# A change to a kernel

A Trainium2 kernel in raw Bass. Each change is traced through the code before it is run; then its result is given, and at the end why.

## The inputs

From the reference program:

~~~python
D_MODEL = 1024
BATCH = 1
SEQ = 1024
DEPTH = 1
N_META = 16
GLA_WIDTH = D_MODEL // 2
GLA_HEADS = 4
GLA_DV = GLA_WIDTH // GLA_HEADS
GLA_DK = GLA_DV // 2
GLA_QK = GLA_HEADS * GLA_DK
GATE_RANK = 16
GATE_NORM = 16.0
CHUNK = 64
SUB = 16
CONV_CH = D_MODEL - GLA_WIDTH
CONV_K = 3
D_FF = 4 * D_MODEL
EPS = 1e-6
PROJ_SIZES = (GLA_QK, GLA_QK, GLA_WIDTH, GLA_WIDTH, GATE_RANK, CONV_CH, CONV_CH, CONV_CH)
PROJ_WIDTH = 2 * GLA_QK + 2 * GLA_WIDTH + GATE_RANK + 3 * CONV_CH
_first_inputs = first_inputs
_narrow_inputs = first_inputs
HEAD_DIM = 64
W_FOX = (D_MODEL * 3 // 8) // HEAD_DIM * HEAD_DIM
N_HEADS_FOX = W_FOX // HEAD_DIM
CONV_CH_2 = D_MODEL // 4
W_DIL = D_MODEL - W_FOX - CONV_CH_2
N_HEADS_DIL = W_DIL // HEAD_DIM
DILATION_PAIRS = ((128, 1), (512, 4), (2048, 16))
CONV_K_2 = 31
FFN_CONV_K = 3
D_FF_2 = ((8 * D_MODEL // 3 + 127) // 128) * 128
Q_BLOCK = 128
OFF_QA = 0
OFF_KA = OFF_QA + W_FOX
OFF_VA = OFF_KA + W_FOX
OFF_FA = OFF_VA + W_FOX
def setup_inputs(seed=0):
    out = dict(first_inputs(seed))
    for name, value in second_inputs(seed + 1).items():
        if name != "x":
            out[name + "_2"] = value
    for name, value in third_inputs(seed + 2).items():
        if name != "x":
            out[name + "_3"] = value
    return out
def setup_inputs(seed=0):
    import zlib
    import numpy as np
    out = dict(_drawn_inputs(seed))
    spreads = {}
    factors = {'norm1_pre_3': 3.638, 'norm1_post_3': 3.91, 'b_pool_3': 3.636}
    for name, (base, spread) in spreads.items():
        noise = np.random.default_rng([zlib.crc32(name.encode()), seed]).standard_normal(out[name].shape)
        drawn = base * np.exp(spread * noise) if base else spread * noise
        out[name] = jnp.asarray(drawn.astype(out[name].dtype))
    for name, factor in factors.items():
        out[name] = (out[name] * factor).astype(out[name].dtype)
    return out
~~~

## The kernel

This version passes the check below. Parts that the changes do not touch are left out, as marked.

~~~python
from contextlib import ExitStack
import numpy as np
import concourse.bass as bass
from concourse import mybir
F = mybir.dt.float32
R = mybir.dt.float32r
BF = mybir.dt.bfloat16
U8 = mybir.dt.uint8
ALU = mybir.AluOpType
ACT = mybir.ActivationFunctionType
AX = mybir.AxisListType
MUL, ADD, SUB, MAX, MIN = ALU.mult, ALU.add, ALU.subtract, ALU.max, ALU.min
P = 128
S = 1024
NMETA = 16
EPS = 1e-6
# ... lines 17 to 23 stand in the diff
COLS = {}
def _columns():
    at = 0
    for name, n in (("norm_mix", 8), ("norm_mlp", 8), ("norm_final", 8), ("b_gate", 2), ("gla_norm", 1),
# ... lines 28 to 35 left out
class Count:
    def __init__(self, sem, step=1):
        self.sem, self.step, self.n, self.at = sem, step, 0, {}
    def inc(self, *names):
        self.n += self.step
        for name in names:
            assert self.at.get(name, self.n) == self.n, name
            self.at[name] = self.n
        return self.sem, self.step
    def __call__(self, name):
        return self.sem, self.at[name]
    def now(self):
        return self.sem, self.n
# ... lines 49 to 51 left out
    def wait_ge(self, sem, value):
        if value > self.passed.get(sem.name, 0):
            self.passed[sem.name] = value
            self.e.wait_ge(sem, value)
# ... lines 56 to 66 left out
def half(hf):
    return slice(512 * hf, 512 * hf + 512)
def blk(c):
    return slice(P * c, P * c + P)
def stream(d):
# ... lines 72 to 74 left out
    def mlp(up, dn, name_up, name_dn, sizes, pairs=False, aux=(), aux_at=()):
        first = [sum(sizes[:g]) for g in range(len(sizes))]
        done = [0]
# ... lines 78 to 140 left out
    w, lo = (2 * LEVELS[li], LEVELS[li]) if li < 7 else (2, li - 7)
    return ap.rearrange("p (n w) -> p n w", w=w)[:, :, lo:lo + max(1, w // 2)]
DUN = [(br, t_, u) for br in range(3) for t_ in range(3) for u in range(8)]
DSEQ = []
# ... lines 145 to 148 left out
FUN = [(t_, qd) for t_ in range(3) for qd in (1, 0)]
# ... lines 150 to 169 left out
SIZES2 = [2] + [4] * 5
FIRST2 = [sum(SIZES2[:g]) for g in range(6)]
def build(nc, d, out):
    ctx = ExitStack()
    with ctx:
        def sem(name):
            return ctx.enter_context(nc.semaphore(name))
        base = -(-nc.sbuf_base // 64) * 64
        XO, HO = base, base + 32768
        GO = HO + 65536
        WO = GO + 65536
        RO = WO + 24576
        TO = RO + 4096
        CO = TO + 12288
        def at(name, off, shape, dt=F):
            return nc.alloc_sbuf_tensor_at(name, list(shape), dt, offset=off)
# ... lines 186 to 194 left out
        X = at("X", XO, [P, 8, S])
        HH, HL = at("HH", HO, [P, 8, S], R), at("HL", HO + 32768, [P, 8, S], R)
        GH, GL = at("GH", GO, [P, 8, S], R), at("GL", GO + 32768, [P, 8, S], R)
        raw = [at(f"raw{i}", WO + 4096 * i, [P, 1024]) for i in range(4)]
        wlo = [at(f"wlo{i}", WO + 4096 * i, [P, 1024], R) for i in range(4)]
        whi = [at(f"whi{i}", WO + 16384 + 4096 * i, [P, 1024], R) for i in range(2)]
        RT = at("RT", RO, [P, S])
        T = [at(f"T{i}", TO + 4096 * i, [P, S]) for i in range(3)]
        ps = [ctx.enter_context(nc.psum_tensor(f"ps{i}", [P, 1024], F)) for i in range(3)]
        misc = ctx.enter_context(nc.psum_tensor("ps3", [P, 1024], F))
        ident = const("ident", [P, P])
        ones = const("ones", [P, P])
        identb = const("identb", [P, P], BF)
        DG2 = const("DG2", [P, NMETA])
        rms = const("rms", [P, 40])
# ... lines 210 to 221 left out
        epsc = const("epsc", [P, 1])
        rx = const("rx", [P, 8])
        pbias, lz, gains = (at("pbias", meta_at, [P, 48]), at("lz", meta_at + 192, [P, 16]),
                            at("gains", meta_at + 256, [P, 32]))
# ... lines 226 to 260 left out
        FM, SRD = at("FM", HO + 15 * 4096 + 3456, [P, 2, 4, 2]), at("SRD", HO + 15 * 4096 + 3520, [P, 8])
        SRF = at("SRF", HO + 15 * 4096 + 3552, [P, 8])
# ... lines 263 to 284 left out
        MIX = unit("MIX", GO, 8, [P, 8, S])
# ... lines 286 to 294 left out
        XR = unit("XR", HO, 0, [P, 8, S])
        ysc = nc.dram_tensor("ysc", (P, 8, S), F, kind="Internal").ap()
        sgsc = nc.dram_tensor("sgsc", (P, 4, S), F, kind="Internal").ap()
        xsc = nc.dram_tensor("xsc", (P, 8, S), F, kind="Internal").ap()
        vsc = nc.dram_tensor("vsc", (S, 384), F, kind="Internal").ap()
        msc = nc.dram_tensor("msc", (S, 36), F, kind="Internal").ap()
        wl = stream(d)
# ... lines 302 to 310 stand in the diff
        def raw_of(name):
            n = int(np.prod(wl[widx[name]][1].shape[1:]))
            return raw[widx[name] % 4][:, 0:n]
        metas = ["gr", "k0", "k1"] + [f"v{m}" for m in range(4)] + [f"{n}{m}" for m in range(4) for n in ("cc", "cx")]
# ... lines 315 to 323 left out
        slot = {}
# ... lines 325 to 362 left out
        def either(name):
            return po(name) if name in po.at else dv(name)
        def before_scores(k, i_):
            if (k, i_) == (0, 7):
                return dv("dm71")
            lo = 4 * FUN[k][1]
# ... lines 369 to 371 left out
        def side_read(x):
# ... lines 373 to 376 left out
            if x[0] == "rd sum":
                return ac("rd sd")
            if x[0] == "rf sum":
# ... lines 380 to 386 stand in the diff
            q.wait_ge(*dv("consts"))
            held = [None] * 3
            turn = [0]
            one, two = rms[:, 8:16], rms[:, 32:40]
            def take(g):
                n = turn[0] % 3
                turn[0] += 1
                if held[n]:
                    q.wait_ge(*freed(held[n]))
                held[n], slot[g] = g, n
                return ps[n]
            def weights(name, nk, m=P):
                return (whi_of(name).rearrange("p (k m) -> p k m", k=nk), wlo_of(name).rearrange("p (k m) -> p k m", k=nk))
            def begin(name, hi, lo, toks, nk, k0=0, m=P, ks=None, between=None):
                whi_, wlo_ = weights(name, nk, m)
                o_ = take(name)
                q.wait_ge(*po("lo " + name))
                ks = ks or list(range(nk))
                if name in metas:
                    meta_rows(name, whi_, wlo_, m)
                def step(n):
# ... lines 408 to 416 left out
                    for tok in toks(k0 + k):
                        q.wait_ge(*tok)
                    first, last = k == ks[0], k == ks[-1]
# ... lines 420 to 425 left out
                        i.then_inc(*pe.inc(name))
                return step
            def job(name, hi, lo, toks, nk, **more):
# ... lines 429 to 434 stand in the diff
                    if n < 8:
                        first(n)
                    if n == lag:
                        second = begin(b, hi, lo, toks, 8)
                    if second:
                        second(n - lag)
            def meta_rows(name, whi_, wlo_, m):
                n = metas.index(name)
                q.wait_ge(*(ac("meta sd") if name == "gr" else dv("zm1") if name == "v0" else ac(metas[n - 1] + " mt")))
# ... lines 444 to 462 left out
            def sums(n, last, lastb=None):
                q.wait_ge(*last)
                for b in range(8):
                    i = e.matmul(misc[:, 512 + b:513 + b], T[2][:, blk(b)], ones[:, 0:1], start=(b == 0), stop=True, skip_group_check=True)
                i.then_inc(*pe.inc(n + " ss"))
                if lastb:
                    q.wait_ge(*lastb)
                    for b in range(8):
                        i = e.matmul(misc[:, 520 + b:521 + b], T[1][:, blk(b)], ones[:, 0:1], start=False, stop=True, skip_group_check=True)
                    i.then_inc(*pe.inc(n + " ssb"))
            def spread(g, r, tok):
                o_ = take(g)
                q.wait_ge(*tok)
                for b in range(8):
                    i = e.transpose(o_[:, blk(b)], r[:, b:b + 1].broadcast_to([P, P]), ident[:])
                i.then_inc(*pe.inc(g))
            def spread_misc(g, r, *tok):
                for t in tok:
                    q.wait_ge(*t)
                for b in range(8):
                    i = e.transpose(misc[:, blk(b)], r[:, b:b + 1].broadcast_to([P, P]), ident[:])
                i.then_inc(*pe.inc(g))
            def turn8(g, src, *tok):
                o_ = take(g)
# ... lines 487 to 491 left out
            hhs, hls = [HH[:, k, :] for k in range(8)], [HL[:, k, :] for k in range(8)]
            ghs, gls = [GH[:, k, :] for k in range(8)], [GL[:, k, :] for k in range(8)]
# ... lines 494 to 497 left out
            def h1(k):
# ... lines 499 to 505 left out
            for m in range(2):
                o_ = take(f"z{m}")
# ... lines 508 to 518 left out
            def fills(name):
                for x in FILL.get(name, ()):
# ... lines 521 to 535 left out
                    elif x[0] == "meta":
                        o_ = take("kdm")
# ... lines 538 to 543 left out
                    elif x[0] == "kv":
                        o_ = take(f"kv{a}")
# ... lines 546 to 557 left out
                    elif x[0] == "front":
                        o_ = take(f"o{a}")
# ... lines 560 to 571 left out
                    elif x[0] == "back":
                        o_ = take(f"oT{a}")
# ... lines 574 to 597 left out
            def row(f):
                e.matmul(misc[:, f:f + 1], adat[:, f % 2, :], ones[:, 0:1], start=True, stop=True).then_inc(*pe.inc(f"row{f}"))
            def row_step(n):
                for f in rows:
                    if f == 0:
                        q.wait_ge(*ac("cx3 mt"))
                    q.wait_ge(*dv(f"red ada{f}"))
                    row(f)
# ... lines 606 to 636 stand in the diff
            mlp("up", "dn", [4] * 8, lambda k: [dv(f"hl2 {k}")], "n2", dv("n2 acc7"), step=row_step)
            row_step(-1)
            def h3(k):
# ... lines 640 to 687 left out
            def side_by(x):
                i = DSEQ.index(x)
                if i > 1:
                    what, m = DSEQ[i - 2]
# ... lines 692 to 854 left out
            for n, (what, g, j) in enumerate(mlp_plan("fup", "fdn", SIZES2)):
# ... lines 856 to 864 left out
                else:
                    s_ = 4 * (g % 2)
# ... lines 867 to 881 left out
            def pool_out(m):
                o_ = take(f"yb{m}")
# ... lines 884 to 894 left out
            def spatial(m):
                o_ = take(f"sp{m}")
# ... lines 897 to 900 left out
                i.then_inc(*pe.inc(f"sp{m}"))
            for m in range(4):
                job(f"zu{m}", hhs, hls, h5, 8)
                if m == 0:
                    pool_out(3)
                elif m == 1:
# ... lines 907 to 922 stand in the diff
            q.wait_ge(*dv("consts"))
            todo = list(cut)
            def highs(upto):
# ... lines 926 to 933 stand in the diff
            def square(n, k, x, *tok, g=None):
                for t in tok:
                    q.wait_ge(*t)
                if k == 0:
                    e.activation(T[2][:], x, ACT.Square).then_inc(*ac.inc(f"{n} sq0"))
                else:
                    if g is None:
                        if k > 2:
                            q.wait_ge(*either(f"{n} acc{k - 2}"))
                    elif k > 1:
                        q.wait_ge(*either(f"{n} acc{k - 1}"))
                    b = T[(k - 1) % 2] if g is None else T[0]
                    e.activation(b[:], x, ACT.Square).then_inc(*ac.inc(f"{n} sq{k}"))
# ... lines 947 to 953 left out
            def root(n, width, double=False):
                q.wait_ge(*pe(n + (" ssb" if double else " ss")))
                e.activation(rms[:, 0:8], misc[:, 512:520], ACT.Sqrt, scale=1.0 / width, bias=epsc[:]).then_inc(*ac.inc(n + " sd"))
                if double:
                    q.wait_ge(*dv(n + " s2"))
                    e.activation(rms[:, 16:24], rms[:, 16:24], ACT.Sqrt, scale=1.0 / width, bias=epsc[:]).then_inc(*ac.inc(n + " sd2"))
# ... lines 960 to 987 left out
            def high(n, x, dst, *tok, scale=1.0):
                for t in tok:
                    q.wait_ge(*t)
                e.activation(dst, x, ACT.Copy, scale=scale).then_inc(*ac.inc(n))
# ... lines 992 to 1030 left out
            def fills(name, only=None):
                for x in FILL.get(name, ()):
# ... lines 1033 to 1047 left out
                    elif x[0] == "front":
                        o_ = ps[slot[f"o{a}"]]
# ... lines 1050 to 1078 left out
            for m in range(4):
# ... lines 1080 to 1090 left out
                e.activation(T[(8 + m) % 3][:], U[:, 2:], ACT.Copy, scale=col("conv1", 3 * m + 2)).then_inc(*ac.inc(f"c1 {m}"))
# ... lines 1092 to 1098 left out
            for m in range(8):
                behind(f"wo{m}")
                if m:
                    high(f"hh2 {m - 1}", X[:, m - 1, :], HH[:, m - 1, :], dv(f"x2 {m - 1}"), dv("yl7"), pe("cb3"), scale=col("norm_mlp", m - 1))
# ... lines 1103 to 1109 stand in the diff
                    if bias:
                        e.activation(t[:], t[:], ACT.Relu, bias=bias(f)).then_inc(*ac.inc(f"{up}r{f}"))
                    q.wait_ge(*dv(f"{up}s{f}"))
                    sl = 4 * (f // 4 % 2) + f % 4
                    if f >= 8:
                        q.wait_ge(*pe(f"{dn}{f // 4 - 2}_7"))
# ... lines 1116 to 1118 left out
                    e.activation(GH[:, sl, :], t[:], ACT.Copy).then_inc(*ac.inc(f"{up}hi{f}"))
                for what, g, j in mlp_plan(up, dn, sizes):
                    if what == "up":
                        f = 4 * g + j
# ... lines 1123 to 1135 stand in the diff
                        if after:
                            after(f"{dn}{g}_{j}")
                        if g == 0 and first_copy:
                            q.wait_ge(*pe(f"{dn}0_{j}"))
# ... lines 1140 to 1148 stand in the diff
                    highs(i + 2)
            def on_last3(m):
                high(f"hh3 {m}", X[:, m, :], HH[:, m, :], dv(f"dn x7 {m}"), *([pe("up31")] if m == 0 else []), scale=gprod[:, m:m + 1])
# ... lines 1152 to 1297 left out
            for m in range(8):
                behind(f"w2o{m}")
                if m == 0:
                    q.wait_ge(*pe("rx sp"))
                    q.wait_ge(*pe("fT31 1"))
                    e.activation(RT[:], ps[slot["rx sp"]][:], ACT.Copy).then_inc(*ac.inc("rx rt", "free rx sp"))
# ... lines 1304 to 1308 left out
            def conv(f, dst):
                q.wait_ge(*dv(f"ct{f}"))
                e.activation(dst[:], T[CT[f][0]][:], ACT.Identity, scale=col("ffn_w", 3 * f + 2), bias=col("ffn_b", f)).then_inc(*ac.inc(f"ct{f}"))
            def gate2(m):
                a_ = T[CT[m][1]]
                conv(m, a_)
                q.wait_ge(*dv(f"cv{m}b"))
                e.activation(a_[:], a_[:], ACT.Silu).then_inc(*ac.inc(f"sl{m}"))
# ... lines 1317 to 1322 stand in the diff
                e.activation(GH[:, 4 * (g % 2) + j, :], T[CT[m][1]][:], ACT.Copy).then_inc(*ac.inc(f"fuphi{m}"))
            def on_last5(m):
                high(f"hh5 {m}", X[:, m, :], HH[:, m, :], dv(f"fdn x5 {m}"), *([pe("fupb21")] if m == 0 else []), scale=gprod[:, 8 + m:9 + m])
# ... lines 1326 to 1329 left out
            q.wait_ge(*dv("gains"))
# ... lines 1331 to 1373 left out
            for m in range(4):
# ... lines 1375 to 1380 left out
                e.activation(ZB[m][0][:], ZB[m][0][:], ACT.Identity, bias=pbias[:, 8 + m:9 + m]).then_inc(*ac.inc(f"zb{m}"))
                if m == 0:
                    q.wait_ge(*dv("bna"))
                    e.activation(RV[:], MV[:, :, 1], ACT.Sqrt, bias=epsc[:]).then_inc(*ac.inc("rv"))
            for m in range(4):
                behind(f"zu{m}")
                if m == 0:
                    yb(3)
                gelu(f"zu{m}", UU[:, m, :], pbias[:, m:m + 1])
            for k in range(4, 8):
# ... lines 1391 to 1418 stand in the diff
                e.tensor_tensor(o, a, b, op).then_inc(*dv.inc(*names))
            def stt(o, a, s_, b, op0, op1, *names):
                e.scalar_tensor_tensor(out=o, in0=a, scalar=s_, in1=b, op0=op0, op1=op1).then_inc(*dv.inc(*names))
            def copy(o, a, *names):
                e.tensor_copy(o, a).then_inc(*dv.inc(*names))
            def by_rt(g, dst, *names):
                q.wait_ge(*pe(g))
                e.tensor_tensor(dst, ps[slot[g]][:], RT[:], MUL).then_inc(*dv.inc("free " + g, *names))
            def low(n, x, g, hi, dst):
                q.wait_ge(*ac(n.replace("hl", "hh")))
                e.scalar_tensor_tensor(out=dst, in0=x, scalar=g, in1=hi.bitcast(F), op0=MUL, op1=SUB).then_inc(*dv.inc(n))
            def square_sum(n, k, g=None):
                if k == 0:
                    return
                b = T[(k - 1) % 2] if g is None else T[0]
                q.wait_ge(*ac(f"{n} sq{k}"))
                if k > 1:
                    q.wait_ge(*either(f"{n} acc{k - 1}"))
                e.tensor_tensor(T[2][:], T[2][:], b[:], ADD).then_inc(*dv.inc(f"{n} acc{k}"))
            def factors(n, double=False):
                s1, r1, s2_, r2, r12 = (rms[:, 8 * i:8 * i + 8] for i in range(5))
# ... lines 1440 to 1613 left out
            def to_x(name, m, *names):
                q.wait_ge(*pe(name))
                tt(X[:, m, :], ps[slot[name]][:], X[:, m, :], ADD, "free " + name, *names)
# ... lines 1617 to 1619 left out
            for m in range(8):
                q.wait_ge(*dma[f"x{m}"]("load2"))
# ... lines 1622 to 1627 left out
            def row_sum(name, f, *tok):
                q.wait_ge(*po(name))
                for t in tok:
                    q.wait_ge(*t)
                e.tensor_reduce(adat[:, f % 2, :], raw_of(name).rearrange("p (k m) -> p m k", k=8), AX.X, ADD).then_inc(*dv.inc("red " + name))
            def row_step(n):
# ... lines 1634 to 1640 stand in the diff
                    if f > 2:
                        q.wait_ge(*po(f"{up}lo{f - 3}"))
                    if bias:
                        tt(t[:], ps[slot[f"{up}{f}"]][:], RT[:], MUL, f"{up}t{f}", f"free {up}{f}")
                        q.wait_ge(*ac(f"{up}r{f}"))
                    else:
                        stt(t[:], ps[slot[f"{up}{f}"]][:], 0.0, RT[:], MAX, MUL, f"{up}t{f}", f"free {up}{f}")
                        q.wait_ge(*dv.now())
                    tt(t[:], t[:], t[:], MUL, f"{up}s{f}")
                n = 0
                for what, g, j in mlp_plan(up, dn, sizes):
                    if step:
                        step(n)
# ... lines 1654 to 1676 stand in the diff
                weigh("hl3", m, gprod[:, m:m + 1])
                square_sum("n3", m, g=True)
            mlp("up", "dn", [4] * 8, "n2", "dn x", on_last3, step=row_step)
# ... lines 1680 to 1684 left out
            for k in range(8):
                q.wait_ge(*dma[f"x{k}"]("spill1"))
            q.wait_ge(*ac("n3 rt"))
# ... lines 1688 to 1938 left out
            for m in range(4):
# ... lines 1940 to 1952 left out
                for j in range(m + 1):
                    s_ = 1 << j
                    o_ = (a_, b_)[j % 2]
# ... lines 1956 to 1981 left out
            def spatial(m):
                t = T[m % 3]
                q.wait_ge(*pe(f"sp{m}"))
# ... lines 1985 to 1995 left out
            for k in (4, 6):
                q.wait_ge(*ac(f"y3h{k}"))
                tt(HL[:, k, :], YB[:, k - 4, :], HH[:, k, :].bitcast(F), SUB, f"y3l{k}")
# ... lines 1999 to 2043 stand in the diff
            q.wait_ge(*dv("consts"))
            todo = list(cut)
            def lows(upto):
                while todo and widx[todo[0]] <= upto:
                    name = todo.pop(0)
                    q.wait_ge(*ac("hi " + name))
                    e.tensor_tensor(wlo_of(name), raw_of(name), whi_of(name).bitcast(F), SUB).then_inc(*po.inc("lo " + name))
            def behind(name):
                lows(widx[name] + 2)
            def tt(o, a, b, op, *names):
                e.tensor_tensor(o, a, b, op).then_inc(*po.inc(*names))
            def square_sum(n, k):
                q.wait_ge(*ac(f"{n} sq{k}"))
                if k > 1:
                    q.wait_ge(*either(f"{n} acc{k - 1}"))
                tt(T[2][:], T[2][:], T[(k - 1) % 2][:], ADD, f"{n} acc{k}")
# ... lines 2060 to 2064 left out
            def low(n, x, hi, dst, tok):
                q.wait_ge(*tok)
                tt(dst, x, hi.bitcast(F), SUB, n)
# ... lines 2068 to 2105 left out
            def mlp(up, dn, sizes, step=None, on_last=None, late=1):
# ... lines 2107 to 2163 left out
            for n, (what, g, j) in enumerate(mlp_plan("fup", "fdn", SIZES2)):
                if what == "up":
                    m = FIRST2[g] + j
                    behind(f"fupa{m}")
# ... lines 2168 to 2173 stand in the diff
                    row2_step(n, f"fdn{g}_{j}")
                    if g == 5 and j:
                        square_sum_b("n5", j - 1)
# ... lines 2177 to 2193 left out
            for k in (5, 7):
                low(f"y3l{k}", YB[:, k - 4, :], HH[:, k, :], HL[:, k, :], ac(f"y3h{k}"))
            for k in (1, 3):
# ... lines 2197 to 2212 stand in the diff
            def load(sem_name, o, i, name):
                e.dma_start(o, i).then_inc(*dma[sem_name].inc(name))
            def loads(upto):
                while w_todo and w_todo[0] <= upto:
                    j = w_todo.pop(0)
                    name, ap, sp_ = wl[j]
                    if j >= 4:
                        n0, _, sp0 = wl[j - 4]
# ... lines 2221 to 2225 left out
            def behind(name):
                loads(widx[name] + 4)
# ... lines 2228 to 2353 left out
            for k in range(8):
                q.wait_ge(*at_x6(k))
                load(f"x{k}", xsc[:, k, :], X[:, k, :], "spill2")
            for what, g, j in mlp_plan("fa1_", "fa2_", [4] * 8):
                behind(f"fa1_{4 * g + j}" if what == "up" else f"fa2_{g}_{j}")
                if what == "dn" and g == 7 and j == 1:
                    q.wait_ge(*pe("fa1_31"))
# ... lines 2361 to 2370 stand in the diff
        done = [c.at for c in (pe, ac, dv, po)], {n: c.at for n, c in dma.items()}
        (pe, ac, dv, po), dma = counts(Count)
        for c, a in zip((pe, ac, dv, po), done[0]):
# ... lines 2374 to 2378 left out
        def _(e):
            sync(e)
        @block.scalar
        def _(e):
            scalar(e)
        @block.vector
        def _(e):
            vector(e)
        @block.gpsimd
        def _(e):
            gpsimd(e)
        @block.tensor
        def _(e):
# ... lines 2392 to 2497 left out
~~~

## The check

Each version is built for the chip and then run in the instruction-level simulator with its race detector on. The run must end, and the outputs must be finite and agree with the reference within bounds. A version can fail by a data race, a semaphore race, a deadlock, NaN or inf, wrong values, a read of memory that it has not written, or a refusal by the build. The simulator fills memory that was never written with NaN and refuses most reads of bytes that still belong to an earlier tile.

## Change 1, to the kernel above

~~~diff
--- before.py
+++ after.py
@@ -17,7 +17,8 @@
 FF2 = 2816
 NPAIR = FF2 // 128
 ADA_AT = sorted([0, 1, 2] + [n for n in range(4, 88) if (n - 4) % 12 in (0, 1, 2, 5, 7, 9)] + [15, 27, 39])
-ROW_AT = [n for n in range(3, 62) if n % 4]
+ROW_AT = [n for n in range(2, 62) if n < 5 or n == 13 or 14 <= n < 53 and (n - 14) % 12 < 3
+          or n >= 18 and (n - 18) % 12 in range(1, 8)]
 LEVELS = (64, 32, 16, 8, 4, 2, 1)
 NEG = -1e30
 W2 = 6
@@ -302,9 +303,12 @@
         widx = {name: i for i, (name, ap, sp_) in enumerate(wl)}
         cut = [name for name, ap, sp_ in wl if sp_]
         cidx = {name: i for i, name in enumerate(cut)}
+        ring = [name for name in cut if name != "fa1_1"]
+        ridx = {name: i for i, name in enumerate(ring)}
+        WX = at("WX", GO + 4 * 4096, [P, 1024], R)
         def whi_of(name):
             n = int(np.prod(wl[widx[name]][1].shape[1:]))
-            return whi[cidx[name] % 2][:, 0:n]
+            return (WX if name == "fa1_1" else whi[ridx[name] % 2])[:, 0:n]
         def wlo_of(name):
             n = int(np.prod(wl[widx[name]][1].shape[1:]))
             return wlo[widx[name] % 4][:, 0:n]
@@ -380,7 +384,7 @@
                 return ac(f"rf sd{x[1]}")
             return dv(f"{x[0]} {x[1]} 2")
         def at_x6(k):
-            return po(f"x6 {k}") if k else dv(f"x6 {k}")
+            return po(f"x6 {k} 1")
         def tensor(e):
             q = Waits(e)
             q.wait_ge(*dma["const"]("ident"))
@@ -429,6 +433,36 @@
                 step = begin(name, hi, lo, toks, nk, **more)
                 for n in range(nk):
                     step(n)
+            def halves(names, hi, lo, toks, nk, k0=0, between=None, along=False):
+                parts = []
+                for hf in range(2):
+                    order = [(n, k) for k in range(nk) for n in range(len(names))] if along else [(n, k) for n in range(len(names)) for k in range(nk)]
+                    for n, k in order:
+                        if n == len(parts):
+                            parts.append((take(names[n]),) + weights(names[n], nk))
+                            q.wait_ge(*po("lo " + names[n]))
+                        o_, whi_, wlo_ = parts[n]
+                        if between:
+                            between(names[n], hf, k)
+                        for tok in toks(k0 + k, hf):
+                            q.wait_ge(*tok)
+                        e.matmul(o_[:, half(hf)], whi_[:, k, :], hi[k0 + k][:, half(hf)], start=k == 0, stop=False)
+                        e.matmul(o_[:, half(hf)], whi_[:, k, :], lo[k0 + k][:, half(hf)], start=False, stop=False)
+                        i = e.matmul(o_[:, half(hf)], wlo_[:, k, :], hi[k0 + k][:, half(hf)], start=False, stop=k == nk - 1)
+                        if k == nk - 1:
+                            i.then_inc(*pe.inc(names[n] if hf else names[n] + " h0"))
+            def sums_half(n, hf, at_, *tok):
+                for t in tok:
+                    q.wait_ge(*t)
+                for b in range(4):
+                    i = e.matmul(misc[:, at_ + b:at_ + b + 1], T[2][:, blk(4 * hf + b)], ones[:, 0:1], start=(b == 0), stop=True, skip_group_check=True)
+                i.then_inc(*pe.inc(f"{n} ss{hf}"))
+            def spread_half(n, hf, o_, *tok):
+                for t in tok:
+                    q.wait_ge(*t)
+                for b in range(4 * hf, 4 * hf + 4):
+                    i = e.transpose(o_[:, blk(b)], rms[:, 8 + b:9 + b].broadcast_to([P, P]), ident[:])
+                i.then_inc(*pe.inc(f"{n} sp{hf}"))
             def joined(a, b, lag, hi, lo, toks, **more):
                 first, second = begin(a, hi, lo, toks, 8, **more), None
                 for n in range(8 + lag):
@@ -606,31 +640,25 @@
                 rows.clear()
                 if n in ADA_AT:
                     rows.append(ADA_AT.index(n))
-            def mlp(up, dn, sizes, htok, norm, nlast, step=None, joint=False):
-                def norm_in(k):
-                    if k == 2:
-                        sums(norm, nlast)
-                    elif k == 5:
-                        spread_misc(norm + " sp", one, dv(norm + " r1"))
+            def mlp(up, dn, sizes, htok, norm=None, nlast=None, step=None):
                 n = 0
                 for what, g, j in mlp_plan(up, dn, sizes):
-                    if what == "up" and joint and g == 0 and j < 3:
-                        if j == 0:
-                            joined(f"{up}0", f"{up}1", 3, hhs, hls, htok)
-                        elif j == 2:
-                            job(f"{up}2", hhs, hls, htok, 8, between=norm_in)
-                    elif what == "up":
+                    if what == "up":
                         f = 4 * g + j
-                        job(f"{up}{f}", hhs, hls, htok, 8)
+                        if norm or f > 2:
+                            job(f"{up}{f}", hhs, hls, htok, 8)
                         if step:
                             step(n)
-                        if f == 0:
+                        if norm and f == 0:
                             sums(norm, nlast)
-                        if f == 1:
+                        if norm and f == 1:
                             spread(norm + " sp", one, dv(norm + " r1"))
-                    else:
+                    elif norm or (g, j) != (len(sizes) - 1, 7):
                         s_ = 4 * (g % 2)
-                        job(f"{dn}{g}_{j}", ghs, gls, lambda k: [po(f"{up}lo{4 * g + k - s_}")], sizes[g], k0=s_)
+                        if norm or (g, j) != (len(sizes) - 1, 6):
+                            job(f"{dn}{g}_{j}", ghs, gls, lambda k: [po(f"{up}lo{4 * g + k - s_}")], sizes[g], k0=s_)
+                        else:
+                            halves([f"{dn}{g}_6", f"{dn}{g}_7"], ghs, gls, lambda k, hf: [po(f"{up}lo{4 * g + k - s_}")], sizes[g], k0=s_, between=tail)
                         if step:
                             step(n)
                     n += 1
@@ -907,16 +935,36 @@
                     spatial(0)
                 if m:
                     spatial(m)
-            for m in range(8):
-                job(f"wo3{m}", hhs, hls, lambda k: [dv(f"y3l{k}") if k % 2 == 0 else po(f"y3l{k}")], 8,
-                    ks=[4, 5, 6, 7, 0, 1, 2, 3])
+            y3 = [dv(f"y3l{k}") if k % 2 == 0 else po(f"y3l{k}") for k in range(8)]
+            for m in range(6):
+                job(f"wo3{m}", hhs, hls, lambda k: [y3[k]], 8, ks=[4, 5, 6, 7, 0, 1, 2, 3])
                 if m == 0:
                     spread("n5 one", one, dv("n5 r12"))
-            sums("nm", dv("nm acc7"))
-            spread("nm sp", one, dv("nm r1"))
-            mlp("fa1_", "fa2_", [4] * 8, lambda k: [dv(f"hl6 {k}")], "nx", dv("nx acc7"), joint=True)
-            sums("nf", dv("nf acc7"))
-            spread("nf sp", one, dv("nf r1"))
+            def mix_norm(name, hf, k):
+                if (name, hf, k) == ("wo36", 1, 4):
+                    sums_half("nm", 0, 512, dv("nm acc7 h0"))
+                elif (name, hf, k) == ("wo37", 1, 1):
+                    spread_half("nm", 0, misc, dv("nm r1 h0"))
+            halves(["wo36", "wo37"], hhs, hls, lambda k, hf: [y3[k]], 8, between=mix_norm)
+            def next_norm(name, hf, k):
+                if (name, hf, k) == ("fa1_0", 0, 3):
+                    sums_half("nm", 1, 512, dv("nm acc7 h1"), ac("nm sd h0"))
+                elif (name, hf, k) == ("fa1_0", 0, 7):
+                    spread_half("nm", 1, misc, dv("nm r1 h1"))
+                elif (name, hf, k) == ("fa1_0", 1, 4):
+                    sums_half("nx", 0, 0, dv("nx acc7 h0"), dv("mixn 7 0"))
+            halves(["fa1_0", "fa1_1", "fa1_2"], hhs, hls, lambda k, hf: [dv(f"hl6 {k} {hf}")], 8, between=next_norm, along=True)
+            sums_half("nx", 1, 512, dv("nx acc7 h1"), dv("mixn 7 1"))
+            spread_half("nx", 0, misc, dv("nx r1 h0"))
+            spread_half("nx", 1, misc, dv("nx r1 h1"))
+            def tail(name, hf, k):
+                if (name, hf, k) == ("fa2_7_7", 1, 1):
+                    sums_half("nf", 0, 512, dv("nf acc7 h0"))
+                elif (name, hf, k) == ("fa2_7_7", 1, 3):
+                    spread_half("nf", 0, misc, dv("nf r1 h0"))
+            mlp("fa1_", "fa2_", [4] * 8, lambda k: [])
+            sums_half("nf", 1, 512, dv("nf acc7 h1"), ac("nf sd h0"))
+            spread_half("nf", 1, misc, dv("nf r1 h1"))
         def scalar(e):
             q = Waits(e)
             q.wait_ge(*dma["const"]("ident"))
@@ -926,8 +974,10 @@
                 while todo and widx[todo[0]] <= upto:
                     name = todo.pop(0)
                     q.wait_ge(*dma[f"w{widx[name] % 4}"](name))
-                    if cidx[name] >= 2:
-                        q.wait_ge(*pe(cut[cidx[name] - 2]))
+                    if name == "fa1_1":
+                        q.wait_ge(*pe("wo30"))
+                    elif ridx[name] >= 2:
+                        q.wait_ge(*pe(ring[ridx[name] - 2]))
                     e.activation(whi_of(name), raw_of(name), ACT.Copy).then_inc(*ac.inc("hi " + name))
             def behind(name):
                 highs(widx[name] + 2)
@@ -1103,7 +1153,7 @@
                     square("n2", m - 1, X[:, m - 1, :])
             high("hh2 7", X[:, 7, :], HH[:, 7, :], dv("x2 7"), scale=col("norm_mlp", 7))
             square("n2", 7, X[:, 7, :])
-            def mlp(up, dn, sizes, norm, pre, bias=None, first_copy=None, after=None, on_last=None, rt_free=(), late=1):
+            def mlp(up, dn, sizes, norm, pre, bias=None, first_copy=None, after=None, on_last=None, rt_free=()):
                 def drain(f):
                     t = T[f % 3]
                     q.wait_ge(*dv(f"{up}t{f}"))
@@ -1123,13 +1173,16 @@
                         behind(f"{up}{f}")
                         if after:
                             after(f"{up}{f}")
-                        if f == late - 1:
+                        if f == 0 and norm:
                             root(norm, 1024)
-                        elif f == late:
+                        elif f == 1 and norm:
                             to_rt(norm, *rt_free)
-                            for n in range(f + 1):
+                            drain(0)
+                            drain(1)
+                        elif f == 2 and not norm:
+                            for n in range(3):
                                 drain(n)
-                        elif f > late:
+                        elif f > 1:
                             drain(f)
                     else:
                         behind(f"{dn}{g}_{j}")
@@ -1140,9 +1193,10 @@
                             for t_ in first_copy[1](j):
                                 q.wait_ge(*t_)
                             e.activation(X[:, j, :], ps[slot[f"{dn}0_{j}"]][:], ACT.Copy).then_inc(*ac.inc(f"{first_copy[0]} {j}", f"free {dn}0_{j}"))
-                        if g == len(sizes) - 1 and j:
+                        if g == len(sizes) - 1 and j and (norm or j < 7):
                             on_last(j - 1)
-                on_last(7)
+                if norm:
+                    on_last(7)
             def after_row(name):
                 i = widx[name] + 1
                 if i < len(wl) and not wl[i][2]:
@@ -1317,6 +1371,9 @@
             def hidden2(g, j):
                 m = FIRST2[g] + j
                 conv(NPAIR + m, T[CT[NPAIR + m][1]])
+                if g and j == SIZES2[g] - 1:
+                    for j_ in range(3 if g == 1 else 1):
+                        behind(f"fdn{g - 1}_{j_}")
                 q.wait_ge(*dv(f"fups{m}"))
                 if g > 1 and j == 0:
                     q.wait_ge(*pe(f"fdn{g - 2}_7"))
@@ -1391,28 +1448,69 @@
                 high(f"y3h{k}", YB[:, k - 4, :], HH[:, k, :], ac(f"yb{k - 4}"), pe("zu3"))
             for k in range(4):
                 high(f"y3h{k}", UU[:, k, :], HH[:, k, :], dv(f"uu{k}"))
-            for m in range(8):
+            def mixed(m, hf=None):
+                h = slice(0, S) if hf is None else half(hf)
+                tag = "" if hf is None else f" h{hf}"
+                o_ = ps[slot[f"wo3{m}"]][:, h]
+                q.wait_ge(*pe(f"wo3{m} h0" if hf == 0 else f"wo3{m}"))
+                if m > 2 and hf != 1:
+                    q.wait_ge(*dv(f"nm acc{m - 2}" if m < 7 else "nm acc5"))
+                t = T[(m - 1) % 2] if m else T[2]
+                e.activation(t[:, h], o_, ACT.Square).then_inc(*ac.inc(f"nm sq{m}{tag}"))
+                e.activation(MIX[:, m, h], o_, ACT.Copy, scale=gains[:, 8 + m:9 + m]).then_inc(*ac.inc(f"mix{m}{tag}", *([] if hf == 0 else [f"free wo3{m}"])))
+            def root_half(n, hf, at_):
+                q.wait_ge(*pe(f"{n} ss{hf}"))
+                e.activation(rms[:, 4 * hf:4 * hf + 4], misc[:, at_:at_ + 4], ACT.Sqrt, scale=1.0 / 1024, bias=epsc[:]).then_inc(*ac.inc(f"{n} sd h{hf}"))
+            for m in range(6):
                 behind(f"wo3{m}")
-                q.wait_ge(*pe(f"wo3{m}"))
                 if m == 0:
                     q.wait_ge(*dv("y3l2"))
                     q.wait_ge(*po("y3l3"))
-                square("nm", m, ps[slot[f"wo3{m}"]][:], *([dv("uu3")] if m == 0 else []))
-                e.activation(MIX[:, m, :], ps[slot[f"wo3{m}"]][:], ACT.Copy, scale=gains[:, 8 + m:9 + m]).then_inc(*ac.inc(f"mix{m}", f"free wo3{m}"))
-            root("nm", 1024)
+                    q.wait_ge(*dv("uu3"))
+                mixed(m)
+            mixed(6, 0)
+            mixed(7, 0)
+            root_half("nm", 0, 512)
+            mixed(6, 1)
+            behind("wo36")
+            highs(widx["fa1_1"])
             done = 0
-            for k in range(8):
-                high(f"hh6 {k}", X[:, k, :], HH[:, k, :], at_x6(k), pe("wo37"), scale=gains[:, 16 + k:17 + k])
-                if k in (0, 1, 2, 4, 6):
-                    square("nx", done, X[:, done, :], *([pe("nm sp")] if k == 0 else []))
-                    done += 1
-            for k in range(done, 8):
-                square("nx", k, X[:, k, :])
+            for hf in range(2):
+                h = half(hf)
+                for k in range(8):
+                    high(f"hh6 {k} {hf}", X[:, k, h], HH[:, k, h], po(f"x6 {k} {hf}"), pe("wo37"), scale=gains[:, 16 + k:17 + k])
+                    if (k, hf) == (1, 0):
+                        mixed(7, 1)
+                        highs(widx["fa1_2"])
+                    elif (k, hf) == (5, 0):
+                        root_half("nm", 1, 512)
+                    elif (k, hf) == (7, 1):
+                        root_half("nx", 0, 0)
+                    t = T[(k - 1) % 2] if k else T[2]
+                    if k == 0:
+                        q.wait_ge(*pe(f"nm ss{hf}"))
+                    elif k > 2:
+                        q.wait_ge(*either(f"nx acc{k - 2} h{hf}"))
+                    else:
+                        q.wait_ge(*dv(f"nm acc7 h{hf}"))
+                    e.activation(t[:, h], X[:, k, h], ACT.Square).then_inc(*ac.inc(f"nx sq{k} h{hf}"))
+            root_half("nx", 1, 512)
+            for hf in range(2):
+                q.wait_ge(*pe(f"nx sp{hf}"))
+                e.activation(RT[:, half(hf)], misc[:, half(hf)], ACT.Copy).then_inc(*ac.inc("nx rt" if hf else "nx rt0"))
             def on_last7(m):
                 square("nf", m, X[:, m, :], dv(f"fa2_ x7 {m}"), *([po("fa1_lo31")] if m == 0 else []))
-            mlp("fa1_", "fa2_", [4] * 8, "nx", [pe("wo37"), at_x6(7)], bias=lambda f: pbias[:, 12 + f:13 + f],
-                late=2, first_copy=("fa2_ x0", lambda j: [dma[f"x{j}"]("spill2"), dv("nx acc7")]), on_last=on_last7, rt_free=[dv("uu3")])
-            root("nf", 1024)
+                e.activation(X[:, m, :], X[:, m, :], ACT.Copy, scale=gains[:, 24 + m:25 + m]).then_inc(*ac.inc(f"xg {m}"))
+            mlp("fa1_", "fa2_", [4] * 8, None, [pe("wo37"), at_x6(7)], bias=lambda f: pbias[:, 12 + f:13 + f],
+                first_copy=("fa2_ x0", lambda j: [dma[f"x{j}"]("spill2"), dv("nx acc7 h1")]), on_last=on_last7)
+            for hf in range(2):
+                h = half(hf)
+                for m in (6, 7):
+                    q.wait_ge(*dv(f"fa2_ x7 {m} h{hf}"))
+                    q.wait_ge(*dv("nf acc4" if m == 6 else "nf acc5"))
+                    e.activation(T[(m - 1) % 2][:, h], X[:, m, h], ACT.Square).then_inc(*ac.inc(f"nf sq{m} h{hf}"))
+                    e.activation(X[:, m, h], X[:, m, h], ACT.Copy, scale=gains[:, 24 + m:25 + m]).then_inc(*ac.inc(f"xg {m} h{hf}"))
+                root_half("nf", hf, 512)
         def vector(e):
             q = Waits(e)
             def tt(o, a, b, op, *names):
@@ -1634,7 +1732,7 @@
                 if n in ADA_AT:
                     f = ADA_AT.index(n)
                     row_sum(f"ada{f}", f, *([pe(f"row{f - 2}")] if f > 1 else []))
-            def mlp(up, dn, sizes, norm, x_name, on_last, bias=False, step=None, first=None, late=1):
+            def mlp(up, dn, sizes, norm, x_name, on_last, bias=False, step=None, first=None):
                 def drain(f):
                     t = T[f % 3]
                     q.wait_ge(*pe(f"{up}{f}"))
@@ -1654,23 +1752,29 @@
                     n += 1
                     if what == "up":
                         f = 4 * g + j
-                        if f == late - 1:
+                        if f == 0 and norm:
                             factors(norm)
-                        elif f == late:
+                        elif f == 1 and norm:
                             q.wait_ge(*ac(norm + " rt"))
-                            for m in range(f + 1):
+                            drain(0)
+                            drain(1)
+                        elif f == 2 and not norm:
+                            q.wait_ge(*ac("nx rt"))
+                            for m in range(3):
                                 drain(m)
-                        elif f > late:
+                        elif f > 1:
                             drain(f)
                     elif g or not first:
                         if g > 1 or g and not first:
                             q.wait_ge(*dv(f"{x_name}{g - 1} {j}"))
                         elif g:
                             q.wait_ge(*first(j))
-                        to_x(f"{dn}{g}_{j}", j, f"{x_name}{g} {j}")
-                        if g == len(sizes) - 1 and j:
+                        if norm or g < len(sizes) - 1 or j < 6:
+                            to_x(f"{dn}{g}_{j}", j, f"{x_name}{g} {j}")
+                        if g == len(sizes) - 1 and j and (norm or j < 7):
                             on_last(j - 1)
-                on_last(7)
+                if norm:
+                    on_last(7)
             def on_last3(m):
                 if m == 0:
                     q.wait_ge(*pe("up31"))
@@ -1999,45 +2103,70 @@
             for k in (0, 2):
                 q.wait_ge(*ac(f"y3h{k}"))
                 tt(HL[:, k, :], UU[:, k, :], HH[:, k, :].bitcast(F), SUB, f"y3l{k}")
-            for m in range(8):
+            def add_half(n, k, hf):
+                h = half(hf)
+                q.wait_ge(*ac(f"{n} sq{k} h{hf}"))
+                if k > 1:
+                    q.wait_ge(*(dv(f"{n} acc5") if k == 6 and n != "nx" else either(f"{n} acc{k - 1} h{hf}")))
+                tt(T[2][:, h], T[2][:, h], T[(k - 1) % 2][:, h], ADD, f"{n} acc{k} h{hf}")
+            def factors_half(n, hf):
+                q.wait_ge(*ac(f"{n} sd h{hf}"))
+                e.reciprocal(rms[:, 8 + 4 * hf:12 + 4 * hf], rms[:, 4 * hf:4 * hf + 4]).then_inc(*dv.inc(f"{n} r1 h{hf}"))
+            for m in range(6):
                 square_sum("nm", m)
                 if m == 0:
                     q.wait_ge(*pe("n5 one"))
                     for k in range(8):
                         q.wait_ge(*ac(f"n5 sqb7"))
                         stt(X[:, k, :], X[:, k, :], col("g_final", k), ps[slot["n5 one"]][:], MUL, MUL, f"x5n {k}", *(("free n5 one",) if k == 7 else ()))
-            factors("nm")
-            q.wait_ge(*pe("nm sp"))
-            def x_ready(k):
-                q.wait_ge(*at_x6(k))
-                low(f"hl6 {k}", X[:, k, :], gains[:, 16 + k:17 + k], HH[:, k, :], HL[:, k, :])
-            for k in range(8):
-                q.wait_ge(*ac(f"mix{k}"))
-                tt(MIX[:, k, :], MIX[:, k, :], ps[slot["nm sp"]][:], MUL, f"mixn {k}", *(("free nm sp",) if k == 7 else ()))
-                if k == 0:
-                    q.wait_ge(*dv.now())
-                    tt(X[:, k, :], X[:, k, :], MIX[:, k, :], ADD, f"x6 {k}")
-                elif k == 2:
-                    x_ready(0)
-                elif k > 2:
-                    x_ready(k - 2)
-            x_ready(6)
-            x_ready(7)
-            for k in range(3, 8):
-                square_sum("nx", k)
+            add_half("nm", 6, 0)
+            add_half("nm", 7, 0)
+            factors_half("nm", 0)
+            add_half("nm", 6, 1)
+            for hf in range(2):
+                h = half(hf)
+                q.wait_ge(*pe(f"nm sp{hf}"))
+                for n in range(11):
+                    if n < 8:
+                        q.wait_ge(*ac(f"mix{n}" if n < 6 else f"mix{n} h{hf}"))
+                        tt(MIX[:, n, h], MIX[:, n, h], misc[:, h], MUL, f"mixn {n} {hf}")
+                    if 2 <= n < 10:
+                        k = n - 2
+                        q.wait_ge(*ac(f"hh6 {k} {hf}"))
+                        stt(HL[:, k, h], X[:, k, h], gains[:, 16 + k:17 + k], HH[:, k, h].bitcast(F), MUL, SUB, f"hl6 {k} {hf}")
+                    if n > 3 and n % 2 == 0:
+                        add_half("nx", n - 3, hf)
+                    if (n, hf) == (3, 0):
+                        add_half("nm", 7, 1)
+                    elif (n, hf) == (7, 0):
+                        factors_half("nm", 1)
+            factors_half("nx", 0)
+            factors_half("nx", 1)
             def on_last7(m):
                 square_sum("nf", m)
             def first_copy_x(j):
                 return ac(f"fa2_ x0 {j}")
-            mlp("fa1_", "fa2_", [4] * 8, "nx", "fa2_ x", on_last7, bias=True, first=first_copy_x, late=2)
-            factors("nf")
-            q.wait_ge(*pe("nf sp"))
-            for k in range(8):
-                stt(X[:, k, :], X[:, k, :], gains[:, 24 + k:25 + k], ps[slot["nf sp"]][:], MUL, MUL, f"xo {k}", *(("free nf sp",) if k == 7 else ()))
-                if k % 2:
-                    q.wait_ge(*dma[f"xr{k}"](f"xr{k}"))
-                    q.wait_ge(*dv.now())
-                    tt(XR[:, k, :], XR[:, k, :], X[:, k, :], ADD, f"out {k}")
+            mlp("fa1_", "fa2_", [4] * 8, None, "fa2_ x", on_last7, bias=True, first=first_copy_x)
+            for hf in range(2):
+                h = half(hf)
+                for m in (6, 7):
+                    name = f"fa2_7_{m}"
+                    q.wait_ge(*pe(name if hf else name + " h0"))
+                    q.wait_ge(*dv(f"fa2_ x6 {m}"))
+                    tt(X[:, m, h], ps[slot[name]][:, h], X[:, m, h], ADD, f"fa2_ x7 {m} h{hf}")
+                for m in (6, 7):
+                    add_half("nf", m, hf)
+                factors_half("nf", hf)
+            for hf in range(2):
+                h = half(hf)
+                q.wait_ge(*pe(f"nf sp{hf}"))
+                for k in range(8):
+                    q.wait_ge(*ac(f"xg {k}" if k < 6 else f"xg {k} h{hf}"))
+                    tt(X[:, k, h], X[:, k, h], misc[:, h], MUL, f"xo {k} {hf}")
+                    if k in (2, 5, 7):
+                        q.wait_ge(*dma[f"xr{k}"](f"xr{k}"))
+                        q.wait_ge(*dv.now())
+                        tt(XR[:, k, h], XR[:, k, h], X[:, k, h], ADD, f"out {k} {hf}")
         def gpsimd(e):
             q = Waits(e)
             q.wait_ge(*dma["const"]("ident"))
@@ -2168,6 +2297,9 @@
                     behind(f"fupb{m}")
                     row2_step(n, f"fupb{m}")
                     sl = 4 * (g % 2) + j
+                    if g and j == SIZES2[g] - 1:
+                        for j_ in range(3 if g == 1 else 1):
+                            behind(f"fdn{g - 1}_{j_}")
                     low(f"fuplo{m}", T[CT[m][1]][:], GH[:, sl, :], GL[:, sl, :], ac(f"fuphi{m}"))
                 else:
                     behind(f"fdn{g}_{j}")
@@ -2197,16 +2329,26 @@
                 low(f"y3l{k}", UU[:, k, :], HH[:, k, :], HL[:, k, :], ac(f"y3h{k}"))
             for m in range(8):
                 behind(f"wo3{m}")
-            for k in range(1, 8):
-                q.wait_ge(*dv(f"mixn {k}"))
-                tt(X[:, k, :], X[:, k, :], MIX[:, k, :], ADD, f"x6 {k}")
-                if k in (3, 5):
-                    square_sum("nx", k // 2)
+            for hf in range(2):
+                h = half(hf)
+                for n in range(10):
+                    if (n, hf) == (3, 0):
+                        lows(widx["fa1_2"])
+                    if n < 8:
+                        q.wait_ge(*dv(f"mixn {n} {hf}"))
+                        tt(X[:, n, h], X[:, n, h], MIX[:, n, h], ADD, f"x6 {n} {hf}")
+                    k = n - 2
+                    if k > 0 and k % 2 == 0 and k < 8:
+                        q.wait_ge(*ac(f"nx sq{k} h{hf}"))
+                        q.wait_ge(*dv(f"nx acc{k - 1} h{hf}"))
+                        tt(T[2][:, h], T[2][:, h], T[(k - 1) % 2][:, h], ADD, f"nx acc{k} h{hf}")
             mlp("fa1_", "fa2_", [4] * 8, late=2)
-            for k in range(0, 8, 2):
-                q.wait_ge(*dv(f"xo {k}"))
-                q.wait_ge(*dma[f"xr{k}"](f"xr{k}"))
-                tt(XR[:, k, :], XR[:, k, :], X[:, k, :], ADD, f"out {k}")
+            for hf in range(2):
+                h = half(hf)
+                for k in (0, 1, 3, 4, 6):
+                    q.wait_ge(*dv(f"xo {k} {hf}"))
+                    q.wait_ge(*dma[f"xr{k}"](f"xr{k}"))
+                    tt(XR[:, k, h], XR[:, k, h], X[:, k, h], ADD, f"out {k} {hf}")
         def sync(e):
             q = Waits(e)
             w_todo = list(range(len(wl)))
@@ -2361,10 +2503,11 @@
                     for k in range(8):
                         q.wait_ge(*dma[f"x{k}"]("spill2"))
                         load(f"xr{k}", XR[:, k, :], xsc[:, k, :], f"xr{k}")
-            for k in range(8):
-                q.wait_ge(*(dv(f"out {k}") if k % 2 else po(f"out {k}")))
-                load("out", out[:, k, :], XR[:, k, :], f"out {k}")
-            q.wait_ge(*dma["out"]("out 7"))
+            for hf in range(2):
+                for k in range(8):
+                    q.wait_ge(*(dv if k in (2, 5, 7) else po)(f"out {k} {hf}"))
+                    load("out", out[:, k, half(hf)], XR[:, k, half(hf)], f"out {k} {hf}")
+            q.wait_ge(*dma["out"]("out 7 1"))
         (pe, ac, dv, po), dma = counts(Draft)
         for fn in (tensor, scalar, vector, gpsimd, sync):
             fn(Tally())
~~~

### Trace

1. The diff in order.
- `ROW_AT`: new positions for the second row series.
- `ring`, `ridx`, `WX`: `fa1_1` gets its own high weight tile at GO+16384, which is GH slot 4. The other high tiles rotate through `whi[0..1]` by `ridx`.
- `at_x6`: now the second-half token on gpsimd.
- Tensor: `halves`, `sums_half`, `spread_half`. `wo36/37`, `fa1_0..2` and `fa2_7_6/7` run by half. The spreads nm, nx and nf move into `misc`.
- Scalar: `highs` waits through `ring`, `hidden2` calls `behind` early, and `mixed`, `root_half` and split nx/nf squares are added. X is scaled in place as `xg`.
- Vector: `add_half`, `factors_half`, split mixn, hl6 and output.
- Gpsimd: early `behind`, split x6 and split output adds.
- Sync: sixteen output DMAs.

2. Does `ROW_AT` still name the same number of rows? The old list is 3..61 (59 values) less the 15 multiples of 4, so 44. The new one is 2,3,4 (3); 13 (1); 14-16, 26-28, 38-40, 50-52 (12); 19-25, 31-37, 43-49, 55-61 (28). That is 44 again, and both end at 61. Whether a row may run at n=2 rests on `row2_step`, whose lines are left out.

3. Do the early `behind` calls in `hidden2` cycle? At g=1, j=3 scalar reaches `behind("fdn0_2")`, hence high `fdn0_4`, which waits for pe `fdn0_2`. That job needs lows 0 and 1 of the hidden group, already issued, and three PSUM slots held by `fupb4`, `fupa5`, `fupb5`. `conv(NPAIR + m, ...)` has already waited for `ct` of the last one. Gpsimd calls the same names before its `low`, so the low parts follow the highs. No row lies in n=6..12 to shift `widx`. For g=2..5 only `fdn{g-1}_0` is called, and it reaches no further than `fdn{g-1}_1`, waiting for an up product. The visible waits have no cycle. The bodies that free `fupb5` are left out.

4. Who else uses the bytes of `WX`? The high of `fa1_1` waits for `pe("wo30")`. `wo30` follows the `spatial` matmuls on the tensor queue, so the readers of VT there have ended. MIX is unit 8 from GO, hence apparently GL and clear of slot 4. The next writer is `GH[:, 4]` in `drain(4)`, behind `fa1_s4`, hence behind pe `fa1_4`, which follows `fa1_1` on the tensor queue.

5. Ring order is wo36, wo37, fa1_0, fa1_2, fa1_3. `fa1_0` waits for `wo36`, `fa1_2` for `wo37`, `fa1_3` for `fa1_0`, `fa1_4` for `fa1_2`. Each wait names the former user of the same `whi` tile. Raw slots: `fa1_2` sits four after `wo36` and is loaded by sync's `behind("wo36")`. `fa1_3` follows `wo37`.

6. Mix norm. Scalar issues mixed(6,0), mixed(7,0), root, mixed(6,1). Tensor issues wo36 h0, wo37 h0, wo36 k0..3 of half 1, then sums nm 0. Those sums need acc7 h0, hence pe `wo37 h0`, already issued. Root follows the sums, `factors_half` follows root, and the spread at wo37 k=1 waits for r1 h0. wo36 can finish before mixed(6,1) waits for it.

T tiles: mixed(6) writes T[1] after acc4, mixed(7) writes T[0] after acc5. Half 1 of both is covered by those same earlier waits. PSUM: half 0 and half 1 of a `ps` tensor are different 2 KiB banks, so scalar's read of half 0 meets no tensor write to half 1.

7. The long interleave, hf=0. Tensor at k=0 must take `fa1_2`, which waits for `free wo37` from mixed(7,1) and for its low. Mixed(7,1) comes after `hh6 1 0`, which needs x6 1 0. Gpsimd gives that at n=1, before `lows(fa1_2)` at n=3. Gpsimd's earlier `behind("wo37")` needs the high of `fa1_1`, issued by scalar before hh6. Vector at n=3 does nm acc7 h1, needing nm sq7 h1, issued before scalar's hh6 2.

Middle trip: vector n=4 gives nx acc1, gpsimd n=4 gives acc2 after sq2, vector n=6 gives acc3. Scalar's sq3 needs acc1, sq4 needs acc2 and sq5 needs acc3, each already reachable. Scalar at k=5 waits for nm ss1; tensor issues it before k=3, needing hl6 2 at vector n=4 and acc7 h1 at n=3. Vector n=7 makes r1 h1. Tensor before k=7 needs hl6 6, at n=8, then spreads. Last trip: n=10 gives acc7 h0 after gpsimd's acc6 at n=8.

8. hf=1: vector starts after nm sp1. Tensor before k=4 waits for nx acc7 h0 and mixn 7 0, both past. Scalar's root nx 0 at k=7 comes after its hh6 7, so tensor needed only hl6 3 1. T[2] half 1 is rewritten after pe nm ss1, and T[0], T[1] after nm acc7 h1. No cycle shows.

9. Banks of `misc` (columns 0-511 A, 512-1023 B). The Trainium skill's PSUM page makes any two engines in one bank and quadrant collide.
- nm sums 0: B. nm spread 0: A.
- nm sums 1: B after `ac("nm sd h0")`, while vector reads A.
- nm spread 1: B after r1 h1, hence after scalar's read.
- nx sums 0: A after `mixn 7 0`, while vector reads B.
- nx sums 1: B after `mixn 7 1`. Spreads A and B each follow their reciprocal.
- nf sums 0: B; spread 0: A; sums 1: B after `nf sd h0`.

Start flags: `start=(b == 0)` clears the bank's bits and later columns overwrite; nothing else is accumulating in that bank then.

10. Freed state in nx. `RT` is rewritten after `uu3`, waited for at m=0, so dropping `rt_free` loses nothing. Vector drains 0..2 follow `nx rt`, which follows all T[2] sums. Gpsimd keeps late=2, matching three drains. `fa1_3` takes `fa1_0`'s slot, freed at drain 0, and scalar reaches it without waiting for `fa1_3`.

11. X overwrites. Spill2 waits for `x6 k 1`; half 0 is earlier on gpsimd. The first copy waits for spill2 and for nx acc7 h1, which is after every hl6 read. For `xg`, the x7 token covers the vector write.

12. Tail. `fa2_7_6/7` skip `to_x` and are added by half. nf sq6 writes T[1] after acc4, sq7 T[0] after acc5, both made by `on_last7` for m up to 5. Tensor at 7_7 half 1, k=1 needs only half-0 work; k=3 exists, since the size is 4, and needs r1 h0, which vector makes before it waits for the half-1 products. `xo` waits for `xg`, and the products match the former g·r·x. Vector adds k=2,5,7, gpsimd 0,1,3,4,6, and sync picks the same split.

13. Does the fresh `rms` use overlap? sd writes 0:4 or 4:8 and r1 8:12 or 12:16. nx r1 is written after vector waited for nm sp0 and sp1; nf r1 comes after `nx rt`. New names each have one producer. Operands stay element aligned, and gpsimd touches no PSUM.

14. No fault stands in the printed lines. The riskiest new access is tensor's nx sums into bank A of `misc` beside vector's mixn; `dv("mixn 7 0")` closes it. What remains is the unseen `row2_step` at n=2 and the early `behind` calls. The forecast is a pass.

Verdict before the run: it passes the check (chance of passing: 77 in 100).

### Result

The version passed the check.

## Why change 1 passed

A near version deadlocked:

~~~text
DeadlockException: Deadlock detected!
simulate(): machine quiescent with 20 timeline(s) still parked — deadlock:
  core 0 I-1015: parked on SemWait { wait: SyncWait { sync_type: semaphore, id: 103, ant_name: Some("pool_done"), wait_mode: sem_ge_imm, wait_value: Some(498), wait_reg: None }, receive_overhead_ns: 0 }
  core 0 I-21859: parked on SemWait { wait: SyncWait { sync_type: semaphore, id: 102, ant_name: Some("dve_done"), wait_mode: sem_ge_imm, wait_value: Some(1233), wait_reg: None }, receive_overhead_ns: 29 }
[cut]
~~~

From that version to this one:

~~~diff
--- before.py
+++ after.py
@@ -2330,8 +2330,9 @@
             for m in range(8):
                 behind(f"wo3{m}")
-            lows(widx["fa1_2"])
             for hf in range(2):
                 h = half(hf)
                 for n in range(10):
+                    if (n, hf) == (3, 0):
+                        lows(widx["fa1_2"])
                     if n < 8:
                         q.wait_ge(*dv(f"mixn {n} {hf}"))
~~~

The place most likely to break was the half-0 interleave between gpsimd and scalar. Scalar makes the high part of `fa1_2` at `(k, hf) == (1, 0)` with `highs(widx["fa1_2"])`. By then it has passed `high(f"hh6 {k} {hf}", ...)` for k=0 and k=1, which wait for `po("x6 0 0")` and `po("x6 1 0")`. Gpsimd makes both tokens inside its half loop. Its `lows` waits for `ac("hi " + name)`. With `if (n, hf) == (3, 0):` the adds for n=0, 1 and 2 are already issued, so scalar can reach the high part.

In the near version `lows(widx["fa1_2"])` stands before the loop. Gpsimd waits for `hi fa1_2`, scalar for `x6 0 0`, and neither moves. The message reports a deadlock with 20 parked timelines. The wait on `pool_done` 498 is likely sync's wait for `x6 0 1`. The wait on `dve_done` 1233 is likely a follower. The message names neither the waiting engine nor the token.

The deciding rule comes from the code: each engine's waits block in program order, so a token cannot precede the wait it depends on. The near version's order on a chip is not run. By the same queue order it would likely hang there too.

The trace in hindsight. Step 7 decided it: "Gpsimd gives that at n=1, before `lows(fa1_2)` at n=3" is the order whose reversal deadlocked. Recounted: `ROW_AT` has 44 entries before and after, and in half 0 vector's `hl6 2` falls at n=4, `hl6 6` at n=8 and `nx acc7 h0` at n=10. Step 1 is wrong in one detail: the nx spread was already in `misc` through `spread_misc`, so only the nm and nf spreads move there. Nothing in the verdict rests on it. Steps 2 and 3 rested on left-out bodies (`row2_step`, the load order, the freeing of `fupb5`), and step 4 guessed MIX's place with "apparently GL". The pass settles in the simulator the doubts about the row at n=2 and the early `behind` calls. The bank orders of step 9 rest on the printed waits.

To carry over. When weight preparation is interleaved with a half-by-half chain across engines, check that each engine issues the tokens the producer needs before it waits for that producer's result.
